# A change to a kernel

A Trainium2 kernel in raw Bass. Each change is traced through the code before it is run; then its result is given, and at the end why.

## The inputs

From the reference program:

~~~python
D_MODEL = 1024
BATCH = 1
SEQ = 512
DEPTH = 1
CHUNK = 64
Q_BLOCK = 128
EPS = 1e-6
D_FF = 2816
N_MOD = 9
CONV_WIDTH = 512
CONV_GROUPS = 8
CONV_K = 3
MLA_HEADS = 4
QK_NOPE = 128
QK_ROPE = 64
V_HEAD = 128
Q_LORA = 384
KV_LORA = 256
ROPE_THETA = 10000.0
MLA_WIDTH = MLA_HEADS * V_HEAD
MIX_WIDTH = CONV_WIDTH + MLA_WIDTH
IN_COLS = 3 * CONV_WIDTH + Q_LORA + KV_LORA + QK_ROPE
kernel_name = "hymba_conv_mla_macaron_adaln_block"
_drawn_inputs = setup_inputs
def setup_inputs(seed: int = 0) -> dict:
    key = jax.random.key(seed)
    ks = iter(jax.random.split(key, 32))
    f32 = jnp.float32
    L = DEPTH
    def nrm(shape, fan_in, scale=1.0):
        return jax.random.normal(next(ks), shape, f32) * (scale * fan_in ** -0.5)
    def gain(shape):
        return 1.0 + 0.05 * jax.random.normal(next(ks), shape, f32)
    x = jax.random.normal(next(ks), (BATCH, SEQ, D_MODEL), f32)
    c = jax.random.normal(next(ks), (BATCH, D_MODEL), f32)
    offset = jax.random.randint(next(ks), (BATCH, 1), 0, 4096)
    positions = (offset + jnp.arange(SEQ)[None, :]).astype(jnp.int32)
    return {
        "x": x,
        "c": c,
        "positions": positions,
        "ada_w": nrm((L, D_MODEL, N_MOD * D_MODEL), D_MODEL, 0.5),
        "ada_b": 0.02 * jax.random.normal(next(ks), (L, N_MOD * D_MODEL), f32),
        "norm_ffn1_g": gain((L, D_MODEL)),
        "ffn1_w1": nrm((L, D_MODEL, D_FF), D_MODEL),
        "ffn1_w3": nrm((L, D_MODEL, D_FF), D_MODEL),
        "ffn1_w2": nrm((L, D_FF, D_MODEL), D_FF),
        "norm_mix_g": gain((L, D_MODEL)),
        "w_in": nrm((L, D_MODEL, IN_COLS), D_MODEL),
        "conv_w": nrm((L, CONV_K, CONV_WIDTH), CONV_K),
        "q_norm_g": gain((L, Q_LORA)),
        "w_uq": nrm((L, Q_LORA, MLA_HEADS * (QK_NOPE + QK_ROPE)), Q_LORA),
        "kv_norm_g": gain((L, KV_LORA)),
        "w_ukv": nrm((L, KV_LORA, MLA_HEADS * (QK_NOPE + V_HEAD)), KV_LORA),
        "out_norm_g": gain((L, MIX_WIDTH)),
        "w_out": nrm((L, MIX_WIDTH, D_MODEL), MIX_WIDTH),
        "norm_ffn2_g": gain((L, D_MODEL)),
        "ffn2_w1": nrm((L, D_MODEL, D_FF), D_MODEL),
        "ffn2_w3": nrm((L, D_MODEL, D_FF), D_MODEL),
        "ffn2_w2": nrm((L, D_FF, D_MODEL), D_FF),
        "final_norm_g": gain((D_MODEL,)),
    }
def setup_inputs(seed=0):
    import zlib
    import numpy as np
    out = dict(_drawn_inputs(seed))
    spreads = {}
    factors = {'norm_ffn1_g': 6.601,
     'norm_mix_g': 2.961,
     'q_norm_g': 8.0,
     'kv_norm_g': 5.431,
     'out_norm_g': 15.742,
     'norm_ffn2_g': 8.0}
    for name, (base, spread) in spreads.items():
        noise = np.random.default_rng([zlib.crc32(name.encode()), seed]).standard_normal(out[name].shape)
        drawn = base * np.exp(spread * noise) if base else spread * noise
        out[name] = __import__('jax').numpy.asarray(drawn.astype(out[name].dtype))
    for name, factor in factors.items():
        out[name] = (out[name] * factor).astype(out[name].dtype)
    return out
~~~

## The kernel

This version passes the check below. Parts that the changes do not touch are left out, as marked.

~~~python
from contextlib import ExitStack
import math
import concourse.bass as bass
from concourse import mybir
F32 = mybir.dt.float32
F32R = mybir.dt.float32r
I32 = mybir.dt.int32
ALU = mybir.AluOpType
ACT = mybir.ActivationFunctionType
AX_X = mybir.AxisListType.X
P = 128
D_MODEL, SEQ, D_FF, N_MOD = 1024, 512, 2816, 9
# ... lines 13 to 15 left out
DT = D_MODEL // P
TT = SEQ // P
FT = D_FF // P
CT = CONV_WIDTH // P
QT, KT = Q_LORA // P, KV_LORA // P
UW = 1024
# ... lines 22 to 29 left out
U_A1 = 0
U_B1 = U_A1 + 2 * FT
# ... lines 32 to 38 left out
N_FFN1, N_MIX, N_KV, N_Q, N_HEAD, N_FFN2, N_FINAL = 0, 1, 2, 3, 4, 8, 9
# ... lines 40 to 52 left out
V_QG, V_KVG, V_OUTG, V_CONV = 104, 107, 109, 117
V_COLS, V_ROWS1 = 129, 104
TURN = 2.0 * math.pi
TURN1 = 6.28125
TURN2 = round((TURN - TURN1) * 2.0 ** 20) / 2.0 ** 20
TURN3 = TURN - TURN1 - TURN2
# ... lines 59 to 67 stand in the diff
FREE = 1
def hybrid_block(nc, x, c, positions, ada_w, ada_b, norm_ffn1_g, ffn1_w1, ffn1_w3, ffn1_w2, norm_mix_g,
                 w_in, conv_w, q_norm_g, w_uq, kv_norm_g, w_ukv, out_norm_g, w_out, norm_ffn2_g,
                 ffn2_w1, ffn2_w3, ffn2_w2, final_norm_g, consts, out):
    with ExitStack() as ctx:
        def sem(name):
            return ctx.enter_context(nc.semaphore(name))
        top = [16512]
        def at(name, shape, dt=F32, offset=None):
            n = 4
            for s in shape[1:]:
                n *= s
            if offset is None:
                offset = top[0]
                top[0] += -(-n // 32) * 32
            return nc.alloc_sbuf_tensor_at(name, shape, dt, offset=offset)
        def place(base, *specs):
            made = []
            for name, shape, dt in specs:
                made.append(at(name, shape, dt, base))
                n = 4
                for s in shape[1:]:
                    n *= s
                base += n
            return made, base
        xres = at("xres", [P, DT, SEQ])
        hh_at = top[0]
        hh = at("hh", [P, DT, SEQ], F32R)
        hl_at = top[0]
        hl = at("hl", [P, DT, SEQ], F32R)
        raw = [at(f"raw{b}", [P, UW]) for b in range(2)]
# ... lines 99 to 101 left out
        vcol = at("vcol", [P, V_COLS + 10])
        mods = at("mods", [P, N_MOD * DT])
        silu_c = at("silu_c", [P, DT])
        c_col = at("c_col", [P, DT])
        sig_c = at("sig_c", [P, DT])
        a_cols = at("a_cols", [P, 3, DT])
        half_gates = at("half_gates", [P, 2, DT])
        cs = at("cs", [P, SEQ])
        rms = at("rms", [P, TT])
        rrms = at("rrms", [P, TT])
# ... lines 112 to 119 stand in the diff
        head_ms = at("head_ms", [P, TT])
        head_pad = at("head_pad", [P, 28])
        nmax_s = at("nmax_s", [P, HEADS * TT])
        nmax = at("nmax", [P, HEADS * TT])
        rsum = at("rsum", [P, HEADS * TT])
        head_eps = at("head_eps", [P, HEADS * TT])
        u_at = top[0]
        ubuf = at("ubuf", [P, 3, SEQ])
        (sigb, sbuf, gbuf), _ = place(u_at, ("sigb", [P, SEQ], F32), ("sbuf", [P, SEQ], F32), ("gbuf", [P, SEQ], F32))
        sq_at = top[0]
# ... lines 130 to 143 stand in the diff
        posf, turns = turned[:, 0:SEQ], turned[:, SEQ:2 * SEQ]
        (zkv, zq, ckh, ckl, cqh, cql), e3 = place(
            region, ("zkv", [P, KT, SEQ], F32), ("zq", [P, QT, SEQ], F32),
            ("ckh", [P, KT, SEQ], F32R), ("ckl", [P, KT, SEQ], F32R),
            ("cqh", [P, QT, SEQ], F32R), ("cql", [P, QT, SEQ], F32R))
        (o_raw,), _ = place(region, ("o_raw", [P, HEADS, SEQ], F32))
        (krh, krl, qnh, qnl, qrh, qrl, knh, knl, vh, vl), e3 = place(
            e3, ("krh", [P, SEQ], F32R), ("krl", [P, SEQ], F32R),
            ("qnh", [P, 2, SEQ], F32R), ("qnl", [P, 2, SEQ], F32R),
# ... lines 153 to 155 left out
        (cbuf, ubufc, cacc), _ = place(e3, ("cbuf", [P, SEQ], F32), ("ubufc", [P, SEQ], F32), ("cacc", [P, SEQ], F32))
# ... lines 157 to 160 left out
        (xg,), _ = place(hh_at, ("xg", [P, DT, SEQ], F32))
        (o_nat,), _ = place(hl_at, ("o_nat", [P, TT, D_MODEL], F32))
        group_wide = (sq[:, 0, :], sq[:, 1, :], turned[:, 0:SEQ], turned[:, SEQ:2 * SEQ])
        pb = [ctx.enter_context(nc.psum_tensor(f"pb{i}", [P, SEQ], F32)) for i in range(8)]
        norm_bank = pb[7]
        ident = kst[:, K_IDENT:K_IDENT + P]
        one_col = kst[:, K_ONE:K_ONE + 1]
        exact_landed, exact_ready = sem("exact_landed"), sem("exact_ready")
        ident_landed, consts_landed, pos_landed = sem("ident_landed"), sem("consts_landed"), sem("pos_landed")
        row_done, row_copied = sem("row_done"), sem("row_copied")
# ... lines 171 to 180 stand in the diff
        hi_ready, lo_ready, unit_done = sem("hi_ready"), sem("lo_ready"), sem("unit_done")
        vec_turned, vec_ready, sigc_ready, siluc_ready = sem("vec_turned"), sem("vec_ready"), sem("sigc_ready"), sem("siluc_ready")
        cs_step, cs_ready = sem("cs_step"), sem("cs_ready")
        x_turned, x_copied = sem("x_turned"), sem("x_copied")
        ada_turned, ada_folded, ada_summed = sem("ada_turned"), sem("ada_folded"), sem("ada_summed")
        ada_direct = sem("ada_direct")
        ada_step, mods_ready, cols_ready = sem("ada_step"), sem("mods_ready"), sem("cols_ready")
        sq_ready, sq_added, sacc_clear = sem("sq_ready"), sem("sq_added"), sem("sacc_clear")
        col_done, rms_ready, rrms_ready, bc_done = sem("col_done"), sem("rms_ready"), sem("rrms_ready"), sem("bc_done")
        csq_ready, group_summed, group_rms_ready, group_r_ready = (
            sem("csq_ready"), sem("group_summed"), sem("group_rms_ready"), sem("group_r_ready"))
        u_ready, hh_ready, hl_ready = sem("u_ready"), sem("hh_ready"), sem("hl_ready")
        sig_ready, s_ready, g_ready, gh_ready, gl_ready = sem("sig_ready"), sem("s_ready"), sem("g_ready"), sem("gh_ready"), sem("gl_ready")
        x_upd = sem("x_upd")
        zkv_copied, zq_copied = sem("zkv_copied"), sem("zq_copied")
        kr_roped, kr_dup, krh_ready, krl_ready = sem("kr_roped"), sem("kr_dup"), sem("krh_ready"), sem("krl_ready")
        c_copied, u_conv, conv_step, yc_ready = sem("c_copied"), sem("u_conv"), sem("conv_step"), sem("yc_ready")
        vh_ready, vl_ready = sem("vh_ready"), sem("vl_ready")
        q_done, ph_ready, pl_ready, q_roped = sem("q_done"), sem("ph_ready"), sem("pl_ready"), sem("q_roped")
        s_done, max_ready, nmax_ready = sem("s_done"), sem("max_ready"), sem("nmax_ready")
        exp_ready, eps_ready, ms_ready = sem("exp_ready"), sem("eps_ready"), sem("ms_ready")
        t_done, pth_ready, ptl_ready = sem("t_done"), sem("pth_ready"), sem("ptl_ready")
        pv_done, o_copied, gsq_ready = sem("pv_done"), sem("o_copied"), sem("gsq_ready")
        xg_ready, xg_turned, out_stored = sem("xg_ready"), sem("xg_turned"), sem("out_stored")
        o_scaled = [sem("even_o_scaled"), sem("odd_o_scaled")]
        w1v = [w[0].rearrange("(k p) f -> p k f", p=P) for w in (ffn1_w1, ffn2_w1)]
        w3v = [w[0].rearrange("(k p) f -> p k f", p=P) for w in (ffn1_w3, ffn2_w3)]
# ... lines 208 to 215 left out
        def cols(t, k, n=P):
            return t[:, k * n:(k + 1) * n]
        X_BANK = (0, 1, 2, 3, 4, 5, 0, 1)
        ROW_BANK = (6, 2, 3, 4)
        PLAIN_BANK, BIAS_BANK = (5, 6), 2
# ... lines 221 to 223 left out
        HALF = DT // 2
# ... lines 225 to 232 left out
        def _(sp):
            sp.dma_start(kst[:, K_IDENT:K_IDENT + P], consts[:, K_IDENT:K_IDENT + P]).then_inc(ident_landed, 16)
            sp.dma_start(vecc[0:DT, :], c[0].rearrange("(r q) -> r q", q=P)).then_inc(vecc_landed, 16)
            for t in range(TT):
                sp.dma_start(x_nat[:, t, :], x[0][t * P:(t + 1) * P, :]).then_inc(x_landed[t], 16)
            def start_load(g):
                v, half = divmod(g, 2)
                col = (D_MODEL if v == 0 else 0) + half * HALF_COLS
                for i in range(4):
                    sp.dma_start(ada_start[:, DT * v + 2 * i:DT * v + 2 * i + 2, half * HALF_COLS:(half + 1) * HALF_COLS],
                                 adav[:, 2 * i:2 * i + 2, col:col + HALF_COLS]).then_inc(start_landed[g][i], 16)
            def load(n, par, src, width=UW):
                sp.wait_ge(lo_ready, n - 1)
# ... lines 246 to 249 left out
                sp.dma_start(dst, src).then_inc(raw_landed[par], 16)
            def up_units(base, f, i):
                col = sp.snap(i * P)
                load(base + 2 * i, 0, w1v[f][:, :, bass.ds(col, P)])
                load(base + 2 * i + 1, 1, w3v[f][:, :, bass.ds(col, P)])
            def down_units(base, f):
                with sp.Fori(0, DT // 2) as m:
                    for s in range(6):
                        p, kk = divmod(s, 3)
                        k0, n = B_FROM[kk], B_SPLIT[kk]
# ... lines 260 to 268 stand in the diff
            load(U_A1 + 3, 1, w3v[0][:, :, P:2 * P])
            sp.dma_start(kst2[:, :, :], consts[:, K_COLS:K_ALL].rearrange("p (a b) -> p a b", a=3)).then_inc(exact_landed, 16)
            sp.dma_start(pos[:, :], positions.partition_broadcast(P).rearrange("p a s -> p (a s)")).then_inc(pos_landed, 16)
            with sp.Fori(2, FT) as i:
                up_units(U_A1, 0, i)
            down_units(U_B1, 0)
            for j, c0 in enumerate([CKV0 + P * t for t in range(KT)] + [CQ0 + P * t for t in range(QT)]):
# ... lines 276 to 294 left out
            for g in range(DT):
                half, t = divmod(g, TT)
                sp.wait_ge(o_scaled[g % 2], g // 2 + 1)
                sp.dma_start(outv[:, t, half * SEQ:(half + 1) * SEQ], o_nat[:, t, half * SEQ:(half + 1) * SEQ]).then_inc(out_stored, 16)
            sp.wait_ge(out_stored, 16 * DT)
        @block.gpsimd
        def _(pool):
            row = 0
            for v, n in ((ada_b, 72), (norm_ffn1_g, 8), (norm_mix_g, 8), (norm_ffn2_g, 8)):
                pool.dma_start(vec1[row:row + n, :], v[0].rearrange("(r q) -> r q", q=P)).then_inc(vec1_landed, 16)
                row += n
            pool.dma_start(vec1[row:row + 8, :], final_norm_g.rearrange("(r q) -> r q", q=P)).then_inc(vec1_landed, 16)
            row = 0
            for v, n in ((q_norm_g, QT), (kv_norm_g, KT), (out_norm_g, DT)):
                pool.dma_start(vec2[row:row + n, :], v[0].rearrange("(r q) -> r q", q=P)).then_inc(vec2_landed, 16)
                row += n
# ... lines 311 to 317 stand in the diff
                    pool.dma_start(ada_ring[:, k % 4, :], adav[:, k, bass.ds(j * D_MODEL + 2 * D_MODEL, D_MODEL)]) \
                        .then_inc(ada_landed[k % 4], 16)
            def unit_lo(n):
                pool.wait_ge(hi_ready, n + 1)
                pool.wait_ge(lo_ready, n)
                pool.tensor_tensor(wl[n % 2][:, :], raw[n % 2][:, :], wh[n % 2][:, :].bitcast(F32),
                                   ALU.subtract).then_inc(lo_ready, 1)
            def conv_lo(j):
# ... lines 326 to 328 left out
                pool.tensor_tensor(hl[:, j, :], ubuf[:, idx % 3, :], hh[:, j, :].bitcast(F32), ALU.subtract).then_inc(hl_ready, 1)
# ... lines 330 to 339 left out
        def _(act):
            def split_hi(n, par, landed):
                act.wait_ge(raw_landed[par], landed)
                if not isinstance(n, int) or n >= 2:
                    act.wait_ge(unit_done, n - 1)
                act.activation(wh[par][:, :], raw[par][:, :], ACT.Copy).then_inc(hi_ready, 1)
# ... lines 346 to 360 left out
            def norm_hi(idx, dst, shift=None):
                act.wait_ge(u_ready, idx + 1)
                if shift is None:
                    act.activation(dst, ubuf[:, idx % 3, :], ACT.Copy).then_inc(hh_ready, 1)
# ... lines 365 to 370 left out
            def up(base, f, first=0):
                with act.Fori(first, FT) as i:
                    act.activation(vcol[:, V_COLS + 9:V_COLS + 10], kst[:, K_COLS:K_COLS + 1], ACT.Sigmoid)
                    split_hi(base + 2 * i + 2, 0, 16 * i + landed(base + 2))
                    act.wait_ge(unit_done, base + 2 * i + 1)
                    act.wait_ge(s_ready, FREE + f * FT + i)
                    act.activation(sigb[:, :], pb[0][:, :], ACT.Sigmoid).then_inc(sig_ready, 1)
                    split_hi(base + 2 * i + 3, 1, 16 * i + landed(base + 2))
                    act.wait_ge(g_ready, FREE + f * FT + i + 1)
                    act.activation(gh[:, bass.ds(i, 1), :], gbuf[:, :].unsqueeze(1), ACT.Copy).then_inc(gh_ready, 1)
            def down(base, n, upd, final=False):
                with act.Fori(0, DT // 2) as m:
                    for s in range(6):
                        p, kk = divmod(s, 3)
                        if kk == 2:
                            act.wait_ge(x_upd, upd + 2 * m + p + 1)
                            square(n, 2 * m + p, (SQ_BASE[n] + p) % 2, xres[:, bass.ds(2 * m + p, 1), :])
                        split_hi(base + 6 * m + s + 2, s % 2, 48 * m + landed(base + s + 2))
# ... lines 389 to 393 left out
            act.wait_ge(c_ready, 1)
            act.activation(sig_c[:, :], c_col[:, :], ACT.Sigmoid).then_inc(sigc_ready, 1)
            act.wait_ge(vec_ready, 1)
            sqrt_table(6)
            for t in range(TT):
# ... lines 399 to 405 stand in the diff
                act.wait_ge(row_done, g + 1)
# ... lines 407 to 443 stand in the diff
            act.activation(exact[:, :, :], kst2[:, :, :], ACT.Copy).then_inc(exact_ready, 1)
            act.activation(vcol[:, V_COLS + 9:V_COLS + 10], kst[:, K_COLS:K_COLS + 1], ACT.Sigmoid)
            act.wait_ge(bias_ready, 1)
            act.activation(sigb[:, :], pb[PLAIN_BANK[0]][:, :], ACT.Sigmoid, bias=bias_col[:, 0:1]).then_inc(sig_ready, 1)
            act.wait_ge(g_ready, FREE + 1)
            act.activation(gh[:, 0, :], gbuf[:, :], ACT.Copy).then_inc(gh_ready, 1)
            up(U_A1, 0, 1)
# ... lines 451 to 456 left out
            for j in range(KT + QT + 1):
                n = U_Z + j + 2
                if j + 2 == KT + QT:
                    act.wait_ge(raw_landed[1], landed(n))
                    act.wait_ge(unit_done, n - 1)
# ... lines 462 to 465 left out
                    act.activation(dst[:, :, 96:128], src[:, :, 0:32], ACT.Copy).then_inc(hi_ready, 1)
                else:
                    split_hi(n, n % 2, landed(n))
                act.wait_ge(unit_done, U_Z + j + 1)
                if j < KT:
                    act.activation(zkv[:, j, :], pb[j][:, :], ACT.Copy).then_inc(zkv_copied, 1)
                    act.wait_ge(zkv_copied, j + 1)
                    square(N_KV, j, (SQ_BASE[N_KV] + j) % 2, zkv[:, j, :])
                elif j < KT + QT:
                    q = j - KT
                    act.activation(zq[:, q, :], pb[j][:, :], ACT.Copy).then_inc(zq_copied, 1)
# ... lines 477 to 657 left out
        def _(pe):
            def three(o, pairs, start, stop, check=False):
                last = None
                for j, (sh, sl, mh, ml) in enumerate(pairs):
                    for t, (a, b) in enumerate(((sh, mh), (sh, ml), (sl, mh))):
                        last = pe.matmul(o, a, b, start=start and j == 0 and t == 0,
                                         stop=stop and j == len(pairs) - 1 and t == 2)
                return last
            def unit(n):
                pe.wait_ge(lo_ready, n + 1)
# ... lines 668 to 707 left out
            def up_tile(base, f, i, n_norm):
# ... lines 709 to 713 left out
                h_product(pb[1][:, :], 1, AP_BASE[n_norm]).then_inc(unit_done, 1)
            def down(base, f, n_norm, first, last_pair):
                with pe.Fori(first, last_pair) as m:
                    for s in range(6):
                        p, kk = divmod(s, 3)
                        b = s % 2
                        unit(base + 6 * m + s)
                        if kk == 0:
                            pe.wait_ge(sq_added, ADD_BASE[n_norm] + 2 * m + p - 1)
                        for j in range(B_SPLIT[kk]):
                            k = B_FROM[kk] + j
                            pe.wait_ge(gl_ready, FREE + f * FT + k + 1)
                            last = three(pb[2 + p][:, :], [(cols(wh[b], j), cols(wl[b], j), gh[:, k, :], gl[:, k, :])],
                                         k == 0, k == FT - 1)
                        last.then_inc(unit_done, 1)
            def turn_x(t, k):
                return pe.transpose(pb[X_BANK[k]][:, t * P:(t + 1) * P], x_nat[:, t, k * P:(k + 1) * P], ident)
            def turn_last(k):
                pe.wait_ge(x_copied, k - DT + 3)
                for t in range(TT):
                    last = turn_x(t, k)
                last.then_inc(x_turned, 1)
# ... lines 736 to 738 left out
            for t in range(TT):
                pe.wait_ge(x_landed[t], 16)
                for k in range(DT - 2):
                    last = turn_x(t, k)
                    if t == TT - 1:
                        last.then_inc(x_turned, 1)
            def start_rows(g, ks):
                v, half = divmod(g, 2)
                for k in ks:
                    pe.wait_ge(start_landed[g][k // 2], 16)
                    ins = pe.matmul(pb[ROW_BANK[g]][0:1, :], silu_c[:, k:k + 1],
                                    ada_start[:, DT * v + k, half * HALF_COLS:(half + 1) * HALF_COLS],
                                    start=k == ADA_ON_PE[g][0], stop=k == ADA_ON_PE[g][-1])
                    if k == ADA_ON_PE[g][-1]:
# ... lines 753 to 825 stand in the diff
                pe.wait_ge(ada_folded, v + 1)
                pe.wait_ge(mods_ready, v)
                pe.matmul(pb[4][:, 0:D_MODEL // SQUARE], kst[:, K_DUP32:K_DUP32 + P], folded[:, :],
                          start=True, stop=True).then_inc(ada_summed, 1)
            with pe.Fori(0, (FT - 4) // 3) as j:
                for t in range(3):
                    up_tile(U_A1, 0, 3 * j + t + 2, N_FFN1)
# ... lines 833 to 841 stand in the diff
            warm(WARM_ROOT)
            norm_spread(N_MIX)
            warm(WARM_NORMED)
            first_pair(U_Z, AP_BASE[N_MIX])
            for j in range(2, KT + QT + 1):
                unit(U_Z + j)
                h_product(pb[j][:, :], j % 2, AP_BASE[N_MIX]).then_inc(unit_done, 1)
# ... lines 849 to 855 left out
            with pe.Fori(0, CT // 2) as m:
                for s in range(6):
# ... lines 858 to 861 left out
                    h_product(pb[CONV_BANKS[p][which]][:, :], s % 2, AP_BASE[N_MIX]).then_inc(unit_done, 1)
# ... lines 863 to 865 left out
            def v_unit(k):
# ... lines 867 to 873 left out
                last.then_inc(unit_done, 1)
# ... lines 875 to 1066 left out
        def _(dve):
# ... lines 1068 to 1078 left out
            def inverse(n, spread=True):
                dve.wait_ge(rms_ready, n + 1)
                if n >= 1:
                    dve.wait_ge(bc_done, SPREAD[n] if spread else SPREAD[N_FFN2] + 1)
                dve.reciprocal(rrms[:, :], rms[:, :]).then_inc(rrms_ready, 1)
                if not spread:
                    dve.wait_ge(rrms_ready, n + 1)
# ... lines 1086 to 1135 left out
            def mod_bias(v, col):
# ... lines 1137 to 1141 left out
                last.then_inc(mods_ready, 1)
            def up_tile(base, f, i, early=None, middle=None):
# ... lines 1144 to 1146 left out
                dve.wait_ge(sig_ready, f * FT + i + 1)
                dve.wait_ge(g_ready, FREE + f * FT + i)
# ... lines 1149 to 1151 left out
                dve.wait_ge(unit_done, base + 2 * i + 2)
                dve.wait_ge(s_ready, FREE + f * FT + i + 1)
                dve.wait_ge(gl_ready, FREE + f * FT + i)
                dve.tensor_tensor(gbuf[:, :], sbuf[:, :], pb[1][:, :], ALU.mult).then_inc(g_ready, 1)
                split_lo(base + 2 * i + 3, 1)
                dve.wait_ge(gh_ready, f * FT + i + 1)
                dve.tensor_tensor(gl[:, bass.ds(i, 1), :], gbuf[:, :].unsqueeze(1), gh[:, bass.ds(i, 1), :].bitcast(F32),
                                  ALU.subtract).then_inc(gl_ready, 1)
            def update(d, bank, gate, done, upd):
                dve.wait_ge(unit_done, done)
                xd = xres[:, bass.ds(d, 1), :]
                dve.scalar_tensor_tensor(out=xd, in0=pb[bank][:, :].unsqueeze(1), scalar=gate, in1=xd,
                                         op0=ALU.mult, op1=ALU.add).then_inc(x_upd, 1)
            def down_pair(base, f, n, upd, m, splits=6, sums=2, behind=None):
                for s in range(6):
                    p, kk = divmod(s, 3)
                    if kk == 2:
                        d = 2 * m + p
                        update(d, 2 + p, half_gates[:, f, bass.ds(d, 1)], base + 6 * m + s + 1, upd)
                        if p < sums:
                            add_square(n, 2 * m + p, (SQ_BASE[n] + p) % 2)
                    if s < splits:
                        split_lo(base + 6 * m + s + 2, s % 2)
                    if behind is not None and s in behind:
                        behind[s]()
            dve.memset(kst[:, K_COLS:K_COLS + 1], EPS).then_inc(vec_ready, 1)
            dve.memset(sacc[:, :], 0.0).then_inc(sacc_clear, 1)
            for j, free in enumerate((s_ready, g_ready, gl_ready, u_conv, conv_step, yc_ready)):
                dve.memset(vcol[:, V_COLS + j:V_COLS + j + 1], 0.0).then_inc(free, 1)
# ... lines 1181 to 1186 stand in the diff
                ins.then_inc(cs_step, 1)
                dve.wait_ge(cs_step, step[0])
            def angles():
                freq, offset = (kst[:, K_ROPE + i:K_ROPE + i + 1] for i in range(2))
                dve.wait_ge(pos_landed, 16)
                dve.wait_ge(consts_landed, 16)
                cs_next(dve.tensor_copy(posf[:, :], pos[:, :]))
                cs_next(dve.tensor_scalar(cs[:, :], posf[:, :], freq, None, ALU.mult))
                cs_next(dve.tensor_scalar(turns[:, :], cs[:, :], 1.0 / TURN, offset, ALU.mult, ALU.add))
# ... lines 1196 to 1210 left out
            def start_chunk(g, k):
                v, half = divmod(g, 2)
                n = ADA_DONE[g] + ADA_ON_DVE[g].index(k)
                src = ada_start[:, DT * v + k, half * HALF_COLS:(half + 1) * HALF_COLS]
                part = acc[:, half * HALF_COLS:(half + 1) * HALF_COLS]
                dve.wait_ge(start_landed[g][k // 2], 16)
                if k == ADA_ON_DVE[g][0]:
                    if g >= 2:
                        dve.wait_ge(ada_direct, g - 1)
                    dve.tensor_scalar(part, src, silu_c[:, k:k + 1], None, ALU.mult).then_inc(start_step, 1)
                else:
                    dve.wait_ge(start_step, n)
                    dve.scalar_tensor_tensor(out=part, in0=src, scalar=silu_c[:, k:k + 1], in1=part,
                                             op0=ALU.mult, op1=ALU.add).then_inc(start_step, 1)
            def start_mod(g):
                v, half = divmod(g, 2)
                col = (DT if v == 0 else 0) + HALF * half
                dve.wait_ge(ada_direct, g + 1)
                ins = dve.tensor_tensor(mods[:, col:col + HALF], pb[ROW_BANK[g]][:, 0:HALF], vcol[:, col:col + HALF], ALU.add)
                if g == 3:
                    ins.then_inc(mods_ready, 2)
                else:
                    ins.then_inc(start_mods, 1)
                if v == 0:
                    k0 = HALF * half
                    dve.wait_ge(start_mods, half + 1)
# ... lines 1237 to 1318 stand in the diff
                                     op0=ALU.add, op1=ALU.mult).then_inc(s_ready, 1)
            dve.wait_ge(s_ready, FREE + 1)
            dve.scalar_tensor_tensor(out=gbuf[:, :], in0=pb[PLAIN_BANK[1]][:, :], scalar=bias_col[:, 1:2], in1=sbuf[:, :],
                                     op0=ALU.add, op1=ALU.mult).then_inc(g_ready, 1)
            dve.wait_ge(gh_ready, 1)
            dve.tensor_tensor(gl[:, 0, :], gbuf[:, :], gh[:, 0, :].bitcast(F32), ALU.subtract).then_inc(gl_ready, 1)
            up_tile(U_A1, 0, 1)
            def ada_steps(j, ks):
                for k in ks:
# ... lines 1328 to 1338 left out
            dve.wait_ge(mods_ready, N_MOD - 1)
            for which, mod, gain in ((1, 4, V_GMIX), (2, 7, V_G2)):
                dve.scalar_tensor_tensor(out=a_cols[:, which, :], in0=mods[:, mod * DT:(mod + 1) * DT], scalar=1.0,
                                         in1=vcol[:, gain:gain + DT], op0=ALU.add, op1=ALU.mult).then_inc(cols_ready, 1)
            def half_gate(f, mod):
                dve.tensor_scalar(half_gates[:, f, :], mods[:, mod * DT:(mod + 1) * DT], 0.5, None, ALU.mult).then_inc(cols_ready, 1)
            half_gate(0, 2)
            dve.wait_ge(cols_ready, 5)
            late = N_MOD - 3
            def last_mod():
                mod_bias(N_MOD - 1, (N_MOD - 1) * DT)
                dve.wait_ge(mods_ready, N_MOD)
                half_gate(1, N_MOD - 1)
# ... lines 1352 to 1360 stand in the diff
            for j in range(KT + QT + 1):
                n = U_Z + j + 2
                if j == 0:
                    clear_sum(N_KV, N_MIX)
                if j == KT + 1:
                    apply(SPREAD[N_KV], AP_BASE[N_KV], [(zkv[:, t, :], vcol[:, V_KVG + t:V_KVG + t + 1], None, ckh[:, t, :], ckl[:, t, :])
                                                for t in range(KT)])
                if j + 2 == KT + QT:
                    dve.wait_ge(hi_ready, n + 1)
# ... lines 1370 to 1374 left out
                    dve.tensor_tensor(lo[:, :, 96:128], src[:, :, 0:32], hi[:, :, 96:128], ALU.subtract).then_inc(lo_ready, 1)
# ... lines 1376 to 1385 left out
            dve.wait_ge(unit_done, U_CONV)
# ... lines 1387 to 1389 left out
            with dve.Fori(0, CT // 2) as m:
                for s in range(6):
# ... lines 1392 to 1394 left out
                    if which == 1:
                        dve.wait_ge(c_copied, i + 1)
                        dve.wait_ge(unit_done, U_CONV + 6 * m + s + 1)
# ... lines 1398 to 1614 left out
~~~

## The check

Each version is built for the chip and then run in the instruction-level simulator with its race detector on. The run must end, and the outputs must be finite and agree with the reference within bounds. A version can fail by a data race, a semaphore race, a deadlock, NaN or inf, wrong values, a read of memory that it has not written, or a refusal by the build. The simulator fills memory that was never written with NaN and refuses most reads of bytes that still belong to an earlier tile.

## Change 1, to the kernel above

~~~diff
--- before.py
+++ after.py
@@ -59,9 +59,9 @@
 ROUND = 12582912.0
 SIN_MAX = 3.1415925
 HALF_COLS = D_MODEL // 2
-ADA_ON_PE = ((0, 2, 4, 6), (0, 2, 3, 4, 6, 7), (0, 2, 4), (0, 2, 4))
-ADA_ON_DVE = ((1, 3, 5, 7), (1, 5), (1, 3, 5, 6, 7), (1, 3, 5, 6, 7))
-ADA_DONE = (0, 4, 6, 11, 16)
+ADA_ON_PE = ((0, 2, 4, 6), (0, 2, 4, 6))
+ADA_ON_DVE = ((1, 3, 5, 7), (1, 3, 5, 7), tuple(range(8)), tuple(range(8)))
+ADA_DONE = (0, 4, 8, 16, 24)
 ADA_START = 11
 LAG = 3
 WARM_START, WARM_SQUARES, WARM_ROOT, WARM_NORMED, WARM_HEADS = 5, 11, 4, 14, 9
@@ -112,8 +112,7 @@
         ssq = at("ssq", [P, TT])
         spare = at("spare", [P, 8])
         folded = at("folded", [P, D_MODEL // SQUARE])
-        shift_pair = at("shift_pair", [P, DT, 2], F32R)
-        bias_col = at("bias_col", [P, 16])
+        bias_col = at("bias_col", [P, 32])
         exact = at("exact", [P, 3, P], F32R)
         group_rms = at("group_rms", [P, CT, TT, 2])
         group_r = at("group_r", [P, CT, TT, 2])
@@ -130,14 +129,14 @@
         sq = at("sq", [P, 2, SEQ])
         sacc = at("sacc", [P, SEQ])
         turned = at("turned", [P, D_MODEL])
-        region = -(-top[0] // 128) * 128
+        region = -(-(top[0] - 128) // 256) * 256 + 128
         (gh, gl, ada_ring, acc), end = place(region, ("gh", [P, FT, SEQ], F32R), ("gl", [P, FT, SEQ], F32R),
                                              ("ada_ring", [P, 4, D_MODEL], F32), ("acc", [P, D_MODEL], F32))
         assert end <= 229344, end
         (ada_start, x_nat, vec1, vec2, kst2, vecc), e2 = place(region, ("ada_start", [P, 16, D_MODEL], F32),
                                                    ("x_nat", [P, TT, D_MODEL], F32), ("vec1", [P, P], F32),
                                                    ("vec2", [P, P], F32), ("kst2", [P, 3, P], F32), ("vecc", [P, P], F32))
-        (wh_first, wl_first), _ = place(region + 16 * 4 * D_MODEL, ("wh_first", [P, 2, UW], F32R), ("wl_first", [P, 2, UW], F32R))
+        (raw_first,), _ = place(region + 2 * FT * 4 * SEQ, ("raw_first", [P, 2, UW], F32))
         (ada_rows, pos), _ = place(sq_at, ("ada_rows", [P, SEQ], F32), ("pos", [P, SEQ], I32))
         assert e2 <= region + 2 * FT * 4 * SEQ, e2
         u_first = ada_start[:, 0:DT, 0:SEQ]
@@ -171,10 +170,9 @@
         x_landed = [sem(f"x_landed{t}") for t in range(TT)]
         start_landed = [[sem(f"start_landed{g}_{i}") for i in range(4)] for g in range(4)]
         start_mods, tokens_squared = sem("start_mods"), sem("tokens_squared")
-        vec1_landed, vec2_landed, x_copied_too = sem("vec1_landed"), sem("vec2_landed"), sem("x_copied_too")
+        vec1_landed, vec2_landed = sem("vec1_landed"), sem("vec2_landed")
         vecc_landed, vecc_turned, c_ready, start_step = sem("vecc_landed"), sem("vecc_turned"), sem("c_ready"), sem("start_step")
-        plain_hh, plain_hl, plain_used = sem("plain_hh"), sem("plain_hl"), sem("plain_used")
-        shift_ready, bias_done, bias_ready = sem("shift_ready"), sem("bias_done"), sem("bias_ready")
+        bias_done, bias_ready = sem("bias_done"), sem("bias_ready")
         ada_landed = [sem(f"ada_landed{i}") for i in range(4)]
         raw_landed = [sem("raw_landed0"), sem("raw_landed1")]
         kn_landed = [sem("kn_landed0"), sem("kn_landed1")]
@@ -260,9 +258,9 @@
                         col = sp.snap(m * (2 * P) + p * P)
                         load(base + 6 * m + s, s % 2, w2v[f][:, k0:k0 + n, bass.ds(col, P)], n * P)
             start_load(0)
-            sp.dma_start(raw[0].rearrange("p (k f) -> p k f", k=DT), w1v[0][:, :, 0:P]).then_inc(raw_landed[0], 16)
+            sp.dma_start(raw_first[:, 0, :].rearrange("p (k f) -> p k f", k=DT), w1v[0][:, :, 0:P]).then_inc(raw_landed[0], 16)
             start_load(1)
-            sp.dma_start(raw[1].rearrange("p (k f) -> p k f", k=DT), w3v[0][:, :, 0:P]).then_inc(raw_landed[1], 16)
+            sp.dma_start(raw_first[:, 1, :].rearrange("p (k f) -> p k f", k=DT), w3v[0][:, :, 0:P]).then_inc(raw_landed[1], 16)
             start_load(2)
             start_load(3)
             load(U_A1 + 2, 0, w1v[0][:, :, P:2 * P])
@@ -311,7 +309,7 @@
             pool.dma_start(vec2[row:row + CONV_K * CT, :],
                           conv_w[0].rearrange("t (r q) -> (t r) q", q=P)).then_inc(vec2_landed, 16)
             pool.dma_start(kst[:, P:K_COLS], consts[:, P:K_COLS]).then_inc(consts_landed, 16)
-            pool.wait_ge(raw_landed[1], 32)
+            pool.wait_ge(bias_done, 1)
             with pool.Fori(0, N_MOD - 2) as j:
                 for k in range(DT):
                     pool.wait_ge(ada_step, ADA_START + j * DT + k - 3)
@@ -399,7 +397,7 @@
                 token_squares(t)
             act.wait_ge(tokens_squared, TT)
             act.activation(rms[:, :], ssq[:, :], ACT.Sqrt, scale=1.0 / D_MODEL, bias=kst[:, K_COLS:K_COLS + 1]).then_inc(rms_ready, 1)
-            for k in range(HALF):
+            def copy_x(k):
                 act.wait_ge(x_turned, k + 1)
                 act.activation(xres[:, k, :], pb[X_BANK[k]][:, :], ACT.Copy).then_inc(x_copied, 1)
             def row_copy(g):
@@ -407,37 +405,23 @@
                 if g > 0:
                     act.wait_ge(ada_direct, g)
                 act.activation(ada_rows[0:1, :], pb[ROW_BANK[g]][0:1, :], ACT.Copy).then_inc(row_copied, 1)
-            def first_split(n):
-                act.wait_ge(raw_landed[n], 16)
-                act.wait_ge(x_turned, DT)
-                act.activation(wh_first[:, n, :], raw[n][:, :], ACT.Copy).then_inc(hi_ready, 1)
             def second_split(n):
                 act.wait_ge(raw_landed[n], 32)
                 act.activation(wh[n][:, :], raw[n][:, :], ACT.Copy).then_inc(hi_ready, 1)
-            def plain_hi(k):
-                act.wait_ge(u_ready, k + 1)
-                act.activation(hh[:, k, :], u_first[:, k, :], ACT.Copy).then_inc(plain_hh, 1)
             def shifted_hi(k):
                 act.activation(hh[:, k, :], u_first[:, k, :], ACT.Identity, bias=mods[:, k:k + 1]).then_inc(hh_ready, 1)
+            for k in range(DT - 2):
+                copy_x(k)
             row_copy(0)
-            first_split(0)
-            for k in range(HALF):
-                plain_hi(k)
+            copy_x(DT - 2)
+            copy_x(DT - 1)
             row_copy(1)
-            first_split(1)
-            for k in range(HALF, DT):
-                plain_hi(k)
-            row_copy(2)
             second_split(0)
             act.wait_ge(start_mods, 3)
-            act.wait_ge(plain_used, 1)
             for k in range(HALF):
                 shifted_hi(k)
-            row_copy(3)
             second_split(1)
             act.wait_ge(mods_ready, 2)
-            act.activation(shift_pair[:, :, 0:1], mods[:, 0:DT].unsqueeze(2), ACT.Copy).then_inc(shift_ready, 1)
-            act.wait_ge(unit_done, 2)
             for k in range(HALF, DT):
                 shifted_hi(k)
             act.wait_ge(exact_landed, 16)
@@ -753,73 +737,68 @@
                         ins.then_inc(row_done, 1)
             def start_sum(g):
                 half = g % 2
-                pe.wait_ge(row_copied, g + 1)
-                for col in range(HALF):
-                    pe.matmul(pb[ROW_BANK[g]][:, col:col + 1], ada_rows[0:1, col * P:(col + 1) * P], one_col[0:1, :],
-                              start=col == 0, stop=False, skip_group_check=True)
+                if g < 2:
+                    pe.wait_ge(row_copied, g + 1)
+                    for col in range(HALF):
+                        pe.matmul(pb[ROW_BANK[g]][:, col:col + 1], ada_rows[0:1, col * P:(col + 1) * P], one_col[0:1, :],
+                                  start=col == 0, stop=False, skip_group_check=True)
                 pe.wait_ge(start_step, ADA_DONE[g + 1])
                 for col in range(HALF):
                     at_ = half * HALF_COLS + col * P
                     last = pe.matmul(pb[ROW_BANK[g]][:, col:col + 1], acc[:, at_:at_ + P], one_col,
-                                     start=False, stop=True, skip_group_check=True)
+                                     start=g >= 2 and col == 0, stop=True, skip_group_check=True)
                 last.then_inc(ada_direct, 1)
             def plain_steps(b, ks):
+                pe.wait_ge(raw_landed[b], 16)
                 for k in ks:
-                    pe.wait_ge(plain_hl, k + 1)
-                    last = three(pb[PLAIN_BANK[b]][:, :], [(cols(wh_first[:, b, :], k), cols(wl_first[:, b, :], k), hh[:, k, :], hl[:, k, :])],
-                                 k == 0, k == DT - 1)
+                    pe.wait_ge(u_ready, k + 1)
+                    last = pe.matmul(pb[PLAIN_BANK[b]][:, :], cols(raw_first[:, b, :], k), u_first[:, k, :], start=k == 0, stop=k == DT - 1)
                 return last
             def second_steps(b, ks):
                 for k in ks:
                     pe.wait_ge(hl_ready, k + 1)
                     last = three(pb[b][:, :], [(cols(wh[b], k), cols(wl[b], k), hh[:, k, :], hl[:, k, :])], k == 0, k == DT - 1)
                 return last
-            def bias_steps(b):
-                o = pb[BIAS_BANK][:, 2 * b:2 * b + 2]
-                for k in range(DT):
-                    pe.matmul(o, cols(wh_first[:, b, :], k), shift_pair[:, k, :], start=k == 0, stop=False)
-                    last = pe.matmul(o, cols(wl_first[:, b, :], k), shift_pair[:, k, :], start=False, stop=k == DT - 1)
+            def bias_steps(ks):
+                for b in range(2):
+                    for k in ks:
+                        last = pe.matmul(pb[BIAS_BANK][:, b:b + 1], cols(raw_first[:, b, :], k), mods[:, k:k + 1],
+                                         start=b == 0 and k == 0, stop=k == DT - 1, skip_group_check=True)
                 return last
             pe.wait_ge(siluc_ready, 1)
-            start_rows(0, ADA_ON_PE[0][0:2])
+            start_rows(0, ADA_ON_PE[0])
+            turn_last(DT - 2)
+            turn_last(DT - 1)
             pe.wait_ge(vec1_landed, 16 * 5)
             pe.wait_ge(c_ready, 1)
             pe.transpose(norm_bank[:, 0:V_ROWS1], vec1[0:V_ROWS1, :], ident[0:V_ROWS1, 0:V_ROWS1]).then_inc(vec_turned, 1)
             pe.wait_ge(vec2_landed, 16 * 4)
             pe.transpose(norm_bank[:, P:P + V_COLS - V_ROWS1], vec2[0:V_COLS - V_ROWS1, :],
                          ident[0:V_COLS - V_ROWS1, 0:V_COLS - V_ROWS1]).then_inc(vec_turned, 1)
-            start_rows(0, ADA_ON_PE[0][2:])
-            turn_last(DT - 2)
-            turn_last(DT - 1)
+            pe.wait_ge(consts_landed, 16)
+            start_sum(0)
             pe.wait_ge(vec_ready, 3)
             norm_spread(N_FFN1)
-            pe.wait_ge(consts_landed, 16)
-            start_sum(0)
             pe.wait_ge(x_copied, 3)
             start_rows(1, ADA_ON_PE[1])
-            unit(U_A1)
-            pe.wait_ge(x_copied_too, 2)
+            pe.wait_ge(x_copied, 6)
             plain_steps(0, (0,))
             start_sum(1)
             plain_steps(0, (1, 2, 3))
-            pe.wait_ge(x_copied, 4)
-            start_rows(2, (0, 2))
-            unit(U_A1 + 1)
-            plain_steps(1, range(HALF)).then_inc(plain_used, 1)
-            start_rows(2, (4,))
+            plain_steps(1, range(HALF))
             plain_steps(0, range(HALF, DT)).then_inc(unit_done, 1)
-            start_rows(3, (0,))
+            start_sum(2)
             plain_steps(1, range(HALF, DT)).then_inc(unit_done, 1)
-            start_sum(2)
-            start_rows(3, (2, 4))
+            pe.wait_ge(x_copied, DT)
             unit(U_A1 + 2)
             second_steps(0, range(HALF))
-            start_sum(3)
+            pe.wait_ge(start_mods, 3)
+            bias_steps(range(HALF))
             unit(U_A1 + 3)
             second_steps(1, range(HALF))
-            pe.wait_ge(shift_ready, 2)
-            bias_steps(0)
-            bias_steps(1).then_inc(bias_done, 1)
+            start_sum(3)
+            pe.wait_ge(mods_ready, 2)
+            bias_steps(range(HALF, DT)).then_inc(bias_done, 1)
             second_steps(0, range(HALF, DT)).then_inc(unit_done, 1)
             second_steps(1, range(HALF, DT)).then_inc(unit_done, 1)
             def mod_columns(v):
@@ -833,9 +812,9 @@
                 mod_columns(j + 2)
             up_tile(U_A1, 0, FT - 2, N_FFN1)
             up_tile(U_A1, 0, FT - 1, N_FFN1)
-            down(U_B1, 0, N_MIX, 0, 1)
+            down(U_B1, 0, N_MIX, 0, 2)
             mod_columns(N_MOD - 1)
-            down(U_B1, 0, N_MIX, 1, DT // 2)
+            down(U_B1, 0, N_MIX, 2, DT // 2)
             pe.wait_ge(exact_ready, 1)
             warm(WARM_SQUARES)
             norm_sum_last(N_MIX, (SQ_BASE[N_MIX] + DT - 1) % 2, AP_BASE[N_MIX])
@@ -1181,6 +1160,8 @@
             for j, (free, n) in enumerate(((sq_ready, DT), (sq_added, DT), (ada_step, ADA_START),
                                            (ada_turned, 2), (ada_folded, 2), (ada_summed, 2), (col_done, 1))):
                 dve.memset(spare[:, j:j + 1], 0.0).then_inc(free, n)
+            for j, (free, n) in enumerate(((hi_ready, 2), (lo_ready, 2))):
+                dve.memset(bias_col[:, 8 + j:9 + j], 0.0).then_inc(free, n)
             step = [0]
             def cs_next(ins):
                 step[0] += 1
@@ -1237,82 +1218,53 @@
                     dve.scalar_tensor_tensor(out=a_cols[:, 0, k0:k0 + HALF], in0=mods[:, col:col + HALF], scalar=1.0,
                                              in1=vcol[:, V_G1 + k0:V_G1 + k0 + HALF], op0=ALU.add, op1=ALU.mult).then_inc(cols_ready, 1)
                     dve.wait_ge(cols_ready, half + 1)
-            def first_lo(n):
-                dve.wait_ge(hi_ready, n + 1)
-                dve.tensor_tensor(wl_first[:, n, :], raw[n][:, :], wh_first[:, n, :].bitcast(F32), ALU.subtract).then_inc(lo_ready, 1)
             def plain_u(k):
                 if k == 0:
                     dve.wait_ge(bc_done, 1)
-                if k < HALF:
-                    dve.wait_ge(x_copied, k + 1)
-                else:
-                    dve.wait_ge(x_copied_too, k - HALF + 1)
+                dve.wait_ge(x_copied, k + 1)
                 dve.scalar_tensor_tensor(out=u_first[:, k, :], in0=xres[:, k, :], scalar=a_cols[:, 0, k:k + 1], in1=norm_bank[:, :],
                                          op0=ALU.mult, op1=ALU.mult).then_inc(u_ready, 1)
-            def plain_lo(k):
-                dve.wait_ge(plain_hh, k + 1)
-                dve.tensor_tensor(hl[:, k, :], u_first[:, k, :], hh[:, k, :].bitcast(F32), ALU.subtract).then_inc(plain_hl, 1)
             def shifted_lo(k):
                 dve.wait_ge(hh_ready, k + 1)
                 dve.scalar_tensor_tensor(out=hl[:, k, :], in0=u_first[:, k, :], scalar=mods[:, k:k + 1], in1=hh[:, k, :].bitcast(F32),
                                          op0=ALU.add, op1=ALU.subtract).then_inc(hl_ready, 1)
-            def copy_x(k):
-                dve.wait_ge(x_turned, k + 1)
-                dve.tensor_copy(xres[:, k, :], pb[X_BANK[k]][:, :]).then_inc(x_copied_too, 1)
-            start_chunk(0, 1)
-            start_chunk(0, 3)
+            inverse(N_FFN1)
+            for k in ADA_ON_DVE[0]:
+                start_chunk(0, k)
             dve.wait_ge(vec_turned, 2)
             dve.tensor_copy(vcol[:, 0:V_ROWS1], norm_bank[:, 0:V_ROWS1]).then_inc(vec_ready, 1)
             dve.tensor_copy(vcol[:, V_ROWS1:V_COLS], norm_bank[:, P:P + V_COLS - V_ROWS1]).then_inc(vec_ready, 1)
             dve.wait_ge(vec_ready, 3)
-            inverse(N_FFN1)
-            copy_x(4)
-            copy_x(5)
-            start_chunk(0, 5)
-            start_chunk(0, 7)
-            copy_x(6)
-            copy_x(7)
+            start_chunk(1, 1)
             start_mod(0)
+            start_chunk(1, 3)
             plain_u(0)
-            start_chunk(1, 1)
-            first_lo(0)
+            start_chunk(1, 5)
             plain_u(1)
-            plain_lo(0)
+            start_chunk(1, 7)
             plain_u(2)
-            plain_lo(1)
-            start_chunk(1, 5)
             plain_u(3)
-            plain_lo(2)
-            plain_lo(3)
+            start_chunk(2, 0)
+            start_chunk(2, 1)
             start_mod(1)
-            plain_u(4)
-            first_lo(1)
-            plain_u(5)
-            plain_lo(4)
-            plain_u(6)
-            plain_lo(5)
-            plain_u(7)
-            plain_lo(6)
-            plain_lo(7)
-            for k in ADA_ON_DVE[2]:
+            for k in range(HALF, DT):
+                plain_u(k)
+            for k in range(2, DT):
                 start_chunk(2, k)
             split_lo(U_A1 + 2, 0)
+            start_chunk(3, 0)
+            start_mod(2)
             start_chunk(3, 1)
-            start_mod(2)
-            start_chunk(3, 3)
             for k in range(HALF):
                 shifted_lo(k)
             split_lo(U_A1 + 3, 1)
-            for k in (5, 6, 7):
+            for k in range(2, DT):
                 start_chunk(3, k)
             start_mod(3)
-            dve.wait_ge(shift_ready, 1)
-            dve.tensor_tensor(shift_pair[:, :, 1:2], mods[:, 0:DT].unsqueeze(2), shift_pair[:, :, 0:1].bitcast(F32),
-                              ALU.subtract).then_inc(shift_ready, 1)
             for k in range(HALF, DT):
                 shifted_lo(k)
             dve.wait_ge(bias_done, 1)
-            dve.tensor_reduce(bias_col[:, 0:2], pb[BIAS_BANK][:, 0:4].rearrange("p (b c) -> p b c", c=2), AX_X, ALU.add).then_inc(bias_ready, 1)
+            dve.tensor_copy(bias_col[:, 0:2], pb[BIAS_BANK][:, 0:2]).then_inc(bias_ready, 1)
             dve.wait_ge(bias_ready, 1)
             dve.wait_ge(sig_ready, 1)
             dve.scalar_tensor_tensor(out=sbuf[:, :], in0=pb[PLAIN_BANK[0]][:, :], scalar=bias_col[:, 0:1], in1=sigb[:, :],
@@ -1352,9 +1304,8 @@
             down_pair(U_B1, 0, N_MIX, 0, 0, behind={0: lambda: ada_steps(late, (0, 1)), 1: lambda: ada_steps(late, (2, 3)),
                                                     2: lambda: ada_steps(late, (4,)), 3: lambda: ada_steps(late, (5, 6)),
                                                     4: lambda: (ada_steps(late, (7,)), fold(N_MOD - 1, DT * late + (ADA_START + DT)))})
-            down_pair(U_B1, 0, N_MIX, 0, 1, behind={0: last_mod})
-            with dve.Fori(2, DT // 2 - 1) as m:
-                down_pair(U_B1, 0, N_MIX, 0, m)
+            down_pair(U_B1, 0, N_MIX, 0, 1)
+            down_pair(U_B1, 0, N_MIX, 0, 2, behind={0: last_mod})
             down_pair(U_B1, 0, N_MIX, 0, DT // 2 - 1, sums=1)
             inverse(N_MIX)
             apply_model(N_MIX, 1, 3)
~~~

### Trace

1. The hunks, in order.
- Constants: `ADA_ON_PE` shrinks to two groups, `ADA_ON_DVE` takes all eight chunks of groups 2 and 3, and `ADA_DONE` becomes (0, 4, 8, 16, 24).
- Allocation: `shift_pair` (64 bytes) goes and `bias_col` grows by 64 bytes.
- `region` is rounded to 128 mod 256. `raw_first` replaces `wh_first`/`wl_first`.
- Semaphores: `x_copied_too`, `plain_*` and `shift_ready` go.
- SP: the first two weight tiles land in `raw_first`, still on `raw_landed[0]` and `raw_landed[1]`.
- Pool: the gate of the ring loads becomes `bias_done`.
- ACT: it copies all eight x tiles. The first splits and plain copies go.
- PE: plain products are single fp32 matmuls, the bias products use `mods` directly, and groups 2 and 3 have no row part.
- PE `down`: `mod_columns(N_MOD - 1)` moves behind pair 1.
- DVE: memsets give `hi_ready` and `lo_ready` 2 each, the order is new, and `last_mod` moves to pair 2.

2. Space. Removed and added columns balance at 64 bytes. The placed end is region + 45056 + 45056 + 16384 + 4096 = region + 110592, so the assertion needs region <= 118752. The largest multiple of 128 below that is 118656 = 927*128, which is also 128 mod 256. Any region that fitted before still fits under this assertion. `e2` is 65536 + 16384 + 512 + 512 + 1536 + 512 = 84992, below 90112.

3. `raw_first` starts at region + 90112, on `ada_ring` slots 0 and 1 (8192 bytes), and stops before `acc`. Can a ring load overwrite it while PE reads? `pool.wait_ge(bias_done, 1)` holds the ring loads. The last `bias_steps` matmul increments that semaphore, after all plain products in PE program order. The Trainium skill's TensorE page says matmuls complete in program order. Closed.

4. Group counts on DVE. `start_chunk(0, ...)` takes `start_step` to 4, group 1 to 8, group 2 to 16, group 3 to 24, and `start_sum` waits for 4, 8, 16, 24. `start_chunk(2, 1)` has n = 9 and finds nine increments. `acc` half 0 is rewritten by group 2 after `ada_direct` 1. Group 3 waits for 2. Closed.

5. PSUM banks.
- Bank 5 held x tile 5, and PE waits `x_copied` 6.
- Bank 6 held row group 0. `plain_u(0)` follows `start_mod(0)` on DVE, and `u_ready` orders the plain product after that read.
- Bank 2 waits `x_copied` 3 for the rows. The bias products wait `start_mods` 3, which follows the read by `start_mod(1)`.
- Banks 0 and 1 wait `x_copied` 8.
- In `bias_steps`, `start=b == 0 and k == 0` clears the bank once and column 1 finds its bits clear. In `start_sum` for g >= 2, column 0 starts and columns 1 to 3 overwrite. The later half of the bias adds onto set bits.

6. Operands and data. fp32 `raw_first` against fp32 `u_first` or `mods` is a plain fp32 product from SBUF. `bias_steps(range(HALF))` reads `mods[:, 0:4]`, written by `start_mod(2)` before `start_mods` 3. The other half waits `mods_ready` 2. `u_first` overwrites group 0 only after `ada_direct` 1, and `gh[:, 0]` overwrites `u_first` only after `bias_done`.

7. Is there a cycle of waits? `turn_last` needs `x_copied` 1 and 2, which ACT gives first. `row_copy(0)` needs `start_rows(0)`, already issued. `start_sum(0)` needs that copy and four DVE chunks. `start_sum(2)` needs chunk 16, issued before `start_mod(2)`. `second_split(1)` follows `start_mods` 3, and DVE asks for it only after `start_mod(2)`. In `down`, fold 8 is in pair 0, PE's `mod_columns` follows pair 1, and DVE's `last_mod` is in pair 2. No cycle appears.

8. Credits. `split_lo(U_A1 + 2, 0)` needs `hi_ready` 3: two from the memset and one from `second_split(0)`. ACT can add two at most before the third comes much later, so the memset is always counted. `unit(U_A1 + 2)` needs `lo_ready` 3. The counts agree.

9. What did the old increments order besides the count? `load` has `sp.wait_ge(lo_ready, n - 1)`. For `load(U_A1 + 2, 0, ...)` that is `lo_ready` 1. Formerly it came from `first_lo(0)`, after `first_split(0)` had waited `raw_landed[0]` 16, so the first DMA had fully landed. Now a DVE memset gives 2 near the start. It waits for no DMA.

10. Follow `raw_landed[0]`. SP issues the transfer into `raw_first[:, 0, :]` with +16, then the start loads and raw_first 1, then `load(U_A1 + 2)` into `raw[0]` with +16. Nothing printed between them waits for the first transfer, so both can be in flight. PE now has `pe.wait_ge(raw_landed[b], 16)`. If the first transfer has posted 10 engine increments and the second 6, the value is 16 while part of `raw_first` is missing. The same holds for `raw_landed[1]`, since `load(U_A1 + 3)` needs only `lo_ready` 2.

11. Does queue order save it? Both are issued on SP. The Trainium skill's DMA page says that the engines finish independently, and that two DMAs in flight on one semaphore let a wait pass before the earlier one has landed. It asks for one semaphore per in-flight slot. The start loads in this code do that, with a separate `start_landed[g][i]` each. ACT's `act.wait_ge(raw_landed[n], 32)` needs both transfers in full and is sound. Only PE's wait for 16 is open. The middle of `load` (lines 246 to 249) is left out, but its printed gate does not close this.

12. The early gate also frees the DMA of `pos`, which lies on `sq[1]`, to start sooner beside the squares of the tokens. The destination of `token_squares` is left out, so no finding rests on it.

13. Weighing. Buffers, banks, counts and the moved `last_mod` hold. The fault met first is the wait for `raw_landed` 16 in `plain_steps`, which increments of two unordered DMAs can meet. A race detector should report a semaphore race there. Doubt remains over the left-out lines of `load` and over whether the simulator treats one queue as ordered. The forecast is a semaphore race.

Verdict before the run: it fails with a semaphore race (chance of passing: 27 in 100).

### Result

The version failed with a semaphore race.

~~~text
SemaphoreRace: PE (I-1425) waits for semaphore $142 raw_landed1 >= 16, which can be met by SP (I-148) (incremented it to 16) and also by SP (I-160) (incremented it to 32): on hardware the wait may pass after either.
~~~

## Trying a fix

Step 10 found this. The message's I-148 and I-160 are the two SP transfers that raise `raw_landed1` to 16 and 32, and I-1425 is PE's wait in `plain_steps`. `raw_landed[0]` likewise takes increments from two transfers that can be in flight together. SP must see 16 on each before its next load.

~~~diff
--- before.py
+++ after.py
@@ -264,5 +264,7 @@
             start_load(2)
             start_load(3)
+            sp.wait_ge(raw_landed[0], 16)
             load(U_A1 + 2, 0, w1v[0][:, :, P:2 * P])
+            sp.wait_ge(raw_landed[1], 16)
             load(U_A1 + 3, 1, w3v[0][:, :, P:2 * P])
             sp.dma_start(kst2[:, :, :], consts[:, K_COLS:K_ALL].rearrange("p (a b) -> p a b", a=3)).then_inc(exact_landed, 16)
~~~

Each second increment of `raw_landed` now comes after the 16 that PE counts, so the wait has one meaning. Counts and space stay as they were. SP waits only for transfers it has already issued, so no cycle arises. The remaining risk is step 12: `pos` still has no order after the token squares, whose destination is left out. If they write `sq[:, 1, :]`, a data race would show next. Chance of passing: 70 in 100.

The patched version passed the check.

The run shows, in the simulator and not on a chip, that with the two SP waits no race is reported. The message had named only `raw_landed1`. The waits order more than is needed: neither second load can overlap the first load on its semaphore. "SP must see 16" is too strong, since PE could wait on one semaphore per first tile instead. The risk about `pos` rested on the left-out destination of the token squares; the run reported no such race.

## Why change 1 failed

The deciding rule, from the Trainium skill's DMA page, is one semaphore per in-flight slot when a wait counts only some of the transfers in flight on it. On a shared one, an increment that the wait did not count is safe if it is ordered after the wait, or after the increments that the wait counted.

Before the change, `lo_ready` came from `first_lo`, behind `first_split`, which waited for `raw_landed[n]` 16.

That page reports stale reads on trn2 from this pattern, so a run on the chip could read stale data too.

The trace in hindsight. The forecast of the trace was right. Steps 9 to 11 decided it. Step 11's "Only PE's wait for 16 is open" fits the message.



Step 12 rested on left-out lines and reached no finding. The result settles the doubt about queue order for this wait: the detector does not take the issue order on SP as ordering the increments of I-148 and I-160. The passing run of the patched version met no fault in what steps 2 to 7 cover, in the simulator only.

To carry over. When a semaphore's increment moves to an earlier instruction, as here from a split to a memset, check which DMA the old increment had waited for. If the next load on the same landing semaphore can now start before the earlier transfer has landed, and a wait that counts the earlier one alone is all that shows the waiter that it landed, one of the two needs its own semaphore, or the wait has to take the total of both, or the next load has to be ordered after that wait or after the earlier transfer's increments.
